# A change to a kernel

A Trainium2 kernel in Tile. Each change is traced through the code before it is run; then its result is given, and at the end why.

## The inputs

From the reference program:

~~~python
D_MODEL = 1024
BATCH = 1
SEQ = 512
DEPTH = 2
HEAD_DIM = 64
A_Q_HEADS = 8
A_KV_HEADS = 2
A_BLOCK = 128
WINDOW = 128
ROPE_THETA = 10000.0
B_HEADS = 8
GRID_W = 64
NA_MAX_KH = 8
NA_KW = 16
NA_QBLOCK_W = 16
NA_SPAN_W = 2 * NA_KW
A_Q_DIM = A_Q_HEADS * HEAD_DIM
A_KV_DIM = A_KV_HEADS * HEAD_DIM
B_DIM = B_HEADS * HEAD_DIM
ATTN_IN = A_Q_DIM + 2 * A_KV_DIM + 3 * B_DIM
ATTN_OUT = A_Q_DIM + B_DIM
SSM_D_INNER = 2 * D_MODEL
SSM_HEAD_DIM = 64
SSM_HEADS = SSM_D_INNER // SSM_HEAD_DIM
SSM_GROUPS = 8
SSM_STATE = 128
SSM_CONV = 5
SSM_CHUNK = 128
SSM_CONV_DIM = SSM_D_INNER + 2 * SSM_GROUPS * SSM_STATE
SSM_IN = SSM_D_INNER + SSM_CONV_DIM + 2 * SSM_HEADS
D_FF = 4 * D_MODEL
DN_ALPHA = (2 * DEPTH) ** 0.25
DN_BETA = (8 * DEPTH) ** -0.25
LN_EPS = 1e-5
RMS_EPS = 1e-5
NEG_INF = -1e30
N_ATTN_LAYERS = (DEPTH + 1) // 2
N_SSM_LAYERS = DEPTH // 2
kernel_name = "hybrid_window_natten_ssd_encoder"
_drawn_inputs = setup_inputs
def setup_inputs(seed: int = 0) -> dict:
    key = jax.random.key(seed)
    ks = jax.random.split(key, 20)
    f32 = jnp.float32
    nrm = lambda k, shp, sc: jax.random.normal(k, shp, f32) * sc
    dt0 = jnp.exp(jax.random.uniform(ks[9], (N_SSM_LAYERS, 2 * SSM_HEADS), f32,
                                     jnp.log(1e-3), jnp.log(1e-1)))
    return {
        "x": nrm(ks[0], (BATCH, SEQ, D_MODEL), 1.0),
        "attn_w_in": nrm(ks[1], (N_ATTN_LAYERS, D_MODEL, ATTN_IN), D_MODEL ** -0.5),
        "attn_sink": nrm(ks[2], (N_ATTN_LAYERS, A_Q_HEADS), 1.0),
        "attn_rpb": nrm(ks[3], (N_ATTN_LAYERS, B_HEADS, 2 * NA_MAX_KH - 1, 2 * NA_KW - 1), 0.1),
        "attn_w_out": nrm(ks[4], (N_ATTN_LAYERS, ATTN_OUT, D_MODEL), ATTN_OUT ** -0.5 * DN_BETA),
        "ssm_w_in": nrm(ks[5], (N_SSM_LAYERS, D_MODEL, SSM_IN), D_MODEL ** -0.5),
        "ssm_conv_w": nrm(ks[6], (N_SSM_LAYERS, SSM_CONV, SSM_CONV_DIM), SSM_CONV ** -0.5),
        "ssm_conv_b": nrm(ks[7], (N_SSM_LAYERS, SSM_CONV_DIM), 0.02),
        "ssm_dt_bias": dt0 + jnp.log(-jnp.expm1(-dt0)),
        "ssm_A_log": jnp.log(jax.random.uniform(ks[10], (N_SSM_LAYERS, 2, SSM_HEADS), f32, 1.0, 16.0)),
        "ssm_D": 1.0 + nrm(ks[11], (N_SSM_LAYERS, SSM_HEADS), 0.05),
        "ssm_norm_w": 1.0 + nrm(ks[12], (N_SSM_LAYERS, SSM_D_INNER), 0.05),
        "ssm_w_out": nrm(ks[13], (N_SSM_LAYERS, SSM_D_INNER, D_MODEL), SSM_D_INNER ** -0.5 * DN_BETA),
        "mlp_w1": nrm(ks[14], (DEPTH, D_MODEL, D_FF), D_MODEL ** -0.5),
        "mlp_w2": nrm(ks[15], (DEPTH, D_FF, D_MODEL), D_FF ** -0.5 * DN_BETA),
        "ln1_g": 1.0 + nrm(ks[16], (DEPTH, D_MODEL), 0.05),
        "ln1_b": nrm(ks[17], (DEPTH, D_MODEL), 0.02),
        "ln2_g": 1.0 + nrm(ks[18], (DEPTH, D_MODEL), 0.05),
        "ln2_b": nrm(ks[19], (DEPTH, D_MODEL), 0.02),
    }
def setup_inputs(seed=0):
    import zlib
    import numpy as np
    out = dict(_drawn_inputs(seed))
    spreads = {}
    factors = {'attn_sink': 8.0,
     'attn_rpb': 8.0,
     'ssm_conv_b': 5.224,
     'ssm_D': 6.158,
     'ssm_norm_w': 3.328}
    for name, (base, spread) in spreads.items():
        noise = np.random.default_rng([zlib.crc32(name.encode()), seed]).standard_normal(out[name].shape)
        drawn = base * np.exp(spread * noise) if base else spread * noise
        out[name] = __import__('jax').numpy.asarray(drawn.astype(out[name].dtype))
    for name, factor in factors.items():
        out[name] = (out[name] * factor).astype(out[name].dtype)
    return out
~~~

## The kernel

This version passes the check below. Parts that the changes do not touch are left out, as marked.

~~~python
from contextlib import ExitStack
import numpy as np
import concourse.bass as bass
import concourse.tile as tile
from concourse import mybir
from concourse._compat import with_exitstack
F32 = mybir.dt.float32
F32R = mybir.dt.float32r
AF = mybir.ActivationFunctionType
ALU = mybir.AluOpType
PSUM = bass.MemoryType.PSUM
DRAM = bass.MemoryType.DRAM
P = 128
T = 512
D = 1024
NT = T // P
KD = D // P
# ... lines 18 to 23 left out
G = 8
# ... lines 25 to 33 left out
class Weights:
# ... lines 35 to 42 left out
        self.at = 0
    def prepare(self, after=(), between=None):
# ... lines 45 to 52 left out
        raw = pool.tile([P, 1024], F32, name="w_raw")
# ... lines 54 to 71 left out
    def pop(self):
        return self.ready.pop(0) if self.ready else self.next()
    def next(self, after=()):
        while len(self.ready) < self.ahead + 1 and self.at < len(self.sources):
            self.prepare(after)
        return self.ready.pop(0)
# ... lines 78 to 87 left out
def tile_encoder_trunk(ctx: ExitStack, tc: tile.TileContext, a: dict, out: bass.AP, stop=None):
    nc = tc.nc
    PE, ACT, DVE, POOL = nc.tensor, nc.scalar, nc.vector, nc.gpsimd
    const = ctx.enter_context(tc.tile_pool(name="const", bufs=1))
# ... lines 92 to 105 left out
    def bc(ap, shape):
        return ap.broadcast_to(shape)
# ... lines 108 to 130 left out
    with tc.tile_pool(name="xload", bufs=KD) as xload:
# ... lines 132 to 156 left out
    ac_tok = const.tile([P, NT, 64], F32)
    wdec = const.tile([P, NT, 64], F32)
# ... lines 159 to 169 left out
        PE.matmul(ps, lhs_h, rhs_h, start=first, stop=False)
        PE.matmul(ps, lhs_h, rhs_l, start=False, stop=False)
        PE.matmul(ps, lhs_l, rhs_h, start=False, stop=last)
    def project(ps, chunk, xh, xl, cols=slice(0, T), m=P):
# ... lines 174 to 183 left out
    def run(steps):
        for _ in steps:
            pass
    def split_out(src, hi, lo):
        ACT.activation(hi, src, AF.Copy)
        return DVE.tensor_tensor(lo, src, hi.bitcast(F32), op=ALU.subtract)
    def sweep_lead(yh, yl, banks, chunks, n, first=0):
# ... lines 191 to 202 left out
    class Main:
# ... lines 204 to 222 left out
        def sweep(self, yh, yl, scale_res, finish=None, begun=None, within=None, between=None):
            n = len(yh)
            for hf in range(2):
# ... lines 226 to 236 left out
                for t in range(NT):
# ... lines 238 to 243 left out
                    for p in range(pieces):
# ... lines 245 to 255 left out
                        if scale_res:
                            self.drained = DVE.scalar_tensor_tensor(r[:, pc], r[:, pc], ALPHA, ps,
                                                     op0=ALU.mult, op1=ALU.add)
                        else:
                            DVE.tensor_tensor(r[:, pc], r[:, pc], ps, op=ALU.add)
                        if finish is not None:
                            if hf == 0 and t == 0:
                                self.stats = self.lnp.tile([P, NT, 6], F32, name="stats")
                            if hf == 0:
# ... lines 265 to 267 left out
                    if finish is not None and hf == 1:
                        DVE.tensor_copy(stats[:, 0, :], self.stats[:, t, :])
                        self.norm(t, stats)
# ... lines 271 to 273 left out
        def norm(self, t, stats):
# ... lines 275 to 278 left out
            DVE.tensor_scalar(ve, mv[:, 1:2], LN_EPS, None, op0=ALU.add)
            DVE.tensor_scalar(neg, mv[:, 0:1], -1.0, None, op0=ALU.mult)
            rstd = self.tmp.tile([P, 1], F32, name="rstd")
            POOL.tensor_tensor(rstd, ve, half, op=ALU.pow)
            halves = [slice(hf * 512, hf * 512 + 512) for hf in range(2)]
            us = [self.tmp.tile([P, 512], F32, name="ln_u") for _ in halves]
            for u, cols in zip(us, halves):
                DVE.scalar_tensor_tensor(u, self.res[t][:, cols], neg, self.g[:, cols],
                                         op0=ALU.add, op1=ALU.mult)
            for u, cols in zip(us, halves):
                self.last = DVE.scalar_tensor_tensor(self.res[t][:, cols], u, rstd, self.b[:, cols],
                                                     op0=ALU.mult, op1=ALU.add),
        def new_xT(self):
            self.xT = self.x_slots.hi(), self.x_slots.lo()
        def transpose(self, t):
            ts = slice(t * P, t * P + P)
            for kk in range(KD // 4):
                ks = slice(kk * 4, kk * 4 + 4)
                ps = self.bank("t")
                for j in range(4):
                    k = kk * 4 + j
                    PE.transpose(ps[:, j * P:j * P + P], self.res[t][:, k * P:k * P + P], ident)
                ps_v = ps.rearrange("p (j t) -> p j t", j=4)
                self.turned = split_out(ps_v, self.xT[0][:, ks, ts], self.xT[1][:, ks, ts]),
        def first_tiles(self, n, m=P, then=None):
            xh, xl = rows_of(self.xT[0]), rows_of(self.xT[1])
            chunks = [weights.next(self.last) for i in range(n)]
            banks = [mm_bank() for _ in range(n)]
            ms = m if isinstance(m, tuple) else (m,) * n
            for hf in range(2):
                for i in range(n):
                    project(banks[i], chunks[i], xh, xl, slice(hf * 256, hf * 256 + 256), ms[i])
                    if hf == 0 and i in (1, 2):
                        self.transpose(i + 1)
                    if hf == 1 and then is not None:
                        then(i, banks)
            return banks
        def mlp(self, layer, ends):
            xh, xl = rows_of(self.xT[0]), rows_of(self.xT[1])
            hh, hl = rows_of(self.h_slots.hi()), rows_of(self.h_slots.lo())
            def act(ps, i):
# ... lines 320 to 323 left out
                DVE.tensor_tensor(s, r, r, op=ALU.mult)
                DVE.tensor_tensor(hl[i], s, hh[i].bitcast(F32), op=ALU.subtract)
            for q in range(4):
                first = 0
                if q == 0:
                    first = 4
                    for i, ps in enumerate(self.first_tiles(first)):
                        act(ps, i)
                for i in range(first, 8):
                    ps = mm_bank()
                    project(ps, weights.next(), xh, xl)
# ... lines 335 to 347 left out
    def attention(stack):
        ap = stack.enter_context(tc.tile_pool(name="att", bufs=1))
        wk = stack.enter_context(tc.tile_pool(name="attw", bufs=2))
# ... lines 351 to 362 left out
        DVE.tensor_scalar(nsink, sink, -1.0, None, op0=ALU.mult)
        def rope(ps):
            sw = wk.tile([P, T], F32, name="sw", bufs=1)
            for q, s in enumerate((1, 0, 3, 2)):
                ACT.activation(sw[32 * q:32 * q + 32, :], ps[32 * s:32 * s + 32, :], AF.Copy)
            r = wk.tile([P, T], F32, name="rot", bufs=1)
            DVE.tensor_tensor(r, ps, cos, op=ALU.mult)
            POOL.tensor_tensor(sw, sw, sin, op=ALU.mult)
            DVE.tensor_tensor(r, r, sw, op=ALU.add)
            return r
        def stack_q(src):
            res = []
            for e in range(2):
                s = slice(64 * e, 64 * e + 64)
                o = slice(64 - 64 * e, 128 - 64 * e)
                st = wk.tile([P, T], F32R, name="qst", bufs=5)
                ACT.activation(st[s, :], src[s, :], AF.Copy, scale=QSCALE)
                DVE.scalar_tensor_tensor(st[o, :], src[s, :], QSCALE, st[s, :].bitcast(F32),
                                         op0=ALU.mult, op1=ALU.subtract)
                res.append(st)
# ... lines 383 to 391 left out
        def proj(ps):
            return project_steps(ps, weights.next(), xh, xl)
        vb_d = dram.tile([T, 512], F32, name="vb_d")
        banks = [mm_bank() for _ in range(NT)]
        for c in range(4):
            wh, wl = weights.next()
# ... lines 398 to 410 left out
        run(proj(ka_ps))
        ka = rope(ka_ps)
        k_a = []
        for e in range(2):
            kh = ap.tile([P, T], F32R, name=f"kah{e}")
            kl = ap.tile([P, T], F32R, name=f"kal{e}")
            k_a.append(stack_k(ka, e, kh, kl))
        va_ps = mm_bank()
        run(proj(va_ps))
        vaT = wk.tile([P, T], F32, name="sw", bufs=1)
        ACT.activation(vaT, va_ps, AF.Copy)
        va = ap.tile([P, NT, P], F32)
        def prepare_a(pair, to):
            ps = mm_bank()
            yield from proj(ps)
            to["q"] = stack_q(rope(ps))
            to["k"] = k_a[pair // 2]
        def prepare_b(pair, to):
            vj = wk.tile([P, 4, 2, P], F32, name="vj", bufs=2)
# ... lines 430 to 436 left out
            bias = []
            for e in range(2):
                raw = wk.tile([P, 8, 48], F32, name="rpb", bufs=2)
                nc.sync.dma_start(out=raw.rearrange("p r w -> p (r w)"), in_=a["rpb"][2 * pair + e])
                row = []
                for ty in range(3):
                    bt = wk.tile([P, 8, 32], F32, name=f"bias{ty}", bufs=4)
                    POOL.tensor_tensor(bt, raw[:, :, NA_OFF[ty]:NA_OFF[ty] + 32],
                                       bc(nmask[:, ty:ty + 1, :], [P, 8, 32]), op=ALU.add)
                    row.append(bt)
                bias.append(row)
            to["bias"] = bias
            kps = mm_bank()
            yield from proj(kps)
            to["k"] = []
            for e in range(2):
                kh = wk.tile([P, T], F32R, name="kh", bufs=3)
                kl = wk.tile([P, T], F32R, name="kl", bufs=3)
                to["k"].append(stack_k(kps, e, kh, kl))
            qps = mm_bank()
            yield from proj(qps)
            qb = wk.tile([P, T], F32, name="rot", bufs=1)
# ... lines 459 to 461 left out
        class UnitA:
# ... lines 463 to 466 left out
            def scores(self):
# ... lines 468 to 470 left out
                rm = wk.tile([P, 2], F32, name="rm", bufs=4)
                kh, kl = env["k"]
                self.s = []
                for e in range(2):
                    s_ps = bank("s")
                    q = env["q"][e][:, n * P:n * P + P]
                    PE.matmul(s_ps[:, :w], q, kh[:, keys], start=True, stop=False)
                    PE.matmul(s_ps[:, :w], q, kl[:, keys], start=False, stop=True)
                    s = wk.tile([P, 384], F32, name="s", bufs=6)
                    DVE.tensor_tensor_reduce(s[:, :w], s_ps[:, :w], amask[:, m0:m0 + w], 1.0, NEG,
                                             ALU.add, ALU.max, rm[:, e:e + 1])
                    self.s.append(s)
                hs = slice(2 * self.pair, 2 * self.pair + 2)
                nm = wk.tile([P, 2], F32, name="nm", bufs=4)
                DVE.scalar_tensor_tensor(nm, rm, -1.0, nsink[:, hs], op0=ALU.mult, op1=ALU.min)
                es = wk.tile([P, 2], F32, name="es", bufs=4)
                DVE.tensor_tensor(es, sink[:, hs], nm, op=ALU.add)
                den = wk.tile([P, 2], F32, name="den", bufs=4)
                for e in range(2):
                    ACT.activation(self.s[e][:, :w], self.s[e][:, :w], AF.Exp, bias=nm[:, e:e + 1],
                                   accum_out=den[:, e:e + 1])
                ACT.activation(es, es, AF.Exp)
                rc = wk.tile([P, 2], F32, name="rc", bufs=4)
                DVE.tensor_tensor(den, den, es, op=ALU.add)
                DVE.reciprocal(rc, den)
                for e in range(2):
                    POOL.tensor_tensor(self.s[e][:, :w], self.s[e][:, :w], bc(rc[:, e:e + 1], [P, w]),
                                       op=ALU.mult)
            def turn(self):
                self.pt = []
                for e in range(2):
                    t_ps = bank("t") if e == 0 or self.pair == 3 else mm_bank()
                    for i in range(len(self.blocks)):
                        PE.transpose(t_ps[:, i * P:i * P + P], self.s[e][:, i * P:i * P + P], ident)
                    pt = wk.tile([P, 512], F32, name="pt", bufs=4)
                    ACT.activation(pt[:, :self.w], t_ps[:, :self.w], AF.Copy)
                    self.pt.append(pt)
                    yield
            def values(self):
# ... lines 510 to 513 left out
                for i, b in enumerate(self.blocks):
                    for e in range(2):
                        PE.matmul(o_ps[64 * e:64 * e + 64, self.n * P:self.n * P + P], va[:, b, kv:kv + 64],
# ... lines 517 to 521 left out
        class UnitB:
            def __init__(self, pair, j, env):
                self.pair, self.j, self.env = pair, j, env
            def scores(self):
                j, env = self.j, self.env
                s_ps = bank("s")
                rm = wk.tile([P, 2], F32, name="rm", bufs=4)
                nm = wk.tile([P, 2], F32, name="nm", bufs=4)
                den = wk.tile([P, 2], F32, name="den", bufs=4)
                rc = wk.tile([P, 2], F32, name="rc", bufs=4)
                s = wk.tile([P, 512], F32, name="sb", bufs=3)
                for e in range(2):
                    es = slice(256 * e, 256 * e + 256)
                    for i, kk in enumerate(env["k"][e]):
                        PE.matmul(s_ps[:, es], env["q"][e][:, j * P:j * P + P],
                                  kk.rearrange("p (r c) -> p r c", c=64)[:, :, NA_START[j]:NA_START[j] + 32],
                                  start=(i == 0), stop=(i == 1))
                for e in range(2):
                    es = slice(256 * e, 256 * e + 256)
                    DVE.tensor_tensor_reduce(
                        s[:, es], s_ps[:, es], env["bias"][e][NA_TYPE[j]].rearrange("p r c -> p (r c)"),
                        1.0, NEG, ALU.add, ALU.max, rm[:, e:e + 1])
                DVE.tensor_scalar(nm, rm, -1.0, None, op0=ALU.mult)
                for e in range(2):
                    es = slice(256 * e, 256 * e + 256)
                    ACT.activation(s[:, es], s[:, es], AF.Exp, bias=nm[:, e:e + 1], accum_out=den[:, e:e + 1])
                DVE.reciprocal(rc, den)
                s_v = s.rearrange("p (e k) -> p e k", e=2)
                POOL.tensor_tensor(s_v, s_v, bc(rc.unsqueeze(2), [P, 2, 256]), op=ALU.mult)
                self.s = s
            def turn(self):
                t_ps = bank("t")
                for i in range(4):
                    PE.transpose(t_ps[:, i * P:i * P + P], self.s[:, i * P:i * P + P], ident)
                self.pt = wk.tile([P, 512], F32, name="pt", bufs=4)
                ACT.activation(self.pt, t_ps, AF.Copy)
                yield
                yield
            def values(self):
# ... lines 561 to 565 left out
                for kt in range(2):
                    for e in range(2):
                        PE.matmul(o_v[64 * e:64 * e + 64, :, 16 * j:16 * j + 16],
# ... lines 569 to 574 left out
        envs = [{} for _ in range(8)]
        preparations = [prepare_a(i // 2, envs[i]) if i % 2 == 0 else prepare_b(i // 2, envs[i])
                        for i in range(8)]
        yh, yl = [], []
        oh, ol = [], []
        begun = {}
        def first_sweep():
            begun["banks"] = [mm_bank() for _ in range(NT)]
            begun["gen"] = sweep_lead(yh, yl, begun["banks"], 4, 8)
            yield from begun["gen"]
        run(preparations[0])
        v_ps = bank("s")
        for c in range(NT):
            PE.transpose(v_ps[:, c * P:c * P + P], vaT[:, c * P:c * P + P], ident)
        ACT.activation(va.rearrange("p c d -> p (c d)"), v_ps, AF.Copy)
        run(preparations[1])
# ... lines 591 to 598 left out
        for i in range(len(units) + lag + 1):
            p = i // 4
            if i % 4 == 0 and p < 8:
                if p + 2 < 8:
                    if filler is not None:
                        run(filler)
                    filler = preparations[p + 2]
                elif p == 6:
                    run(filler)
                    filler = first_sweep()
            def fill(slot):
                for _ in range(int(rates[p][4 * (i % 4) + slot])):
                    next(filler, None)
            if i < len(units):
                units[i].scores()
            fill(0)
            if 0 <= i - lag < len(units):
                for slot, _ in enumerate(units[i - lag].turn()):
                    fill(1 + slot)
            else:
                fill(1)
                fill(2)
            if 0 <= i - lag - 1 < len(units):
                o_ps = units[i - lag - 1].values()
                if o_ps is not None:
                    if not yh:
                        oh, ol = rows_of(slots_b.hi()), rows_of(slots_b.lo())
                    h1, h2 = oh[len(yh)], ol[len(yh)]
                    split_out(o_ps, h1, h2)
                    yh.append(h1)
                    yl.append(h2)
            fill(3)
        run(filler)
        return yh, yl, begun["banks"]
    def flat(t):
        return t.rearrange("p c h -> p (c h)")
    def step_sizes(main, ps):
        u_h = main.tmp.tile([P, T], F32, name="relu")
        ACT.activation(u_h[:64, :], ps[:64, :], AF.Identity, bias=dtb)
        dps = main.bank("t")
        for c in range(NT):
            PE.transpose(dps[:, c * 64:c * 64 + 64], u_h[:64, c * P:c * P + P], ident[:64, :64])
        u, e, w = flat(ac_tok), flat(wdec), flat(dt_tok)
        DVE.tensor_copy(u, dps[:, :256])
        DVE.scalar_tensor_tensor(e, u, -1.0, u, op0=ALU.mult, op1=ALU.max)
        pin(ACT.activation(e, e, AF.Exp, scale=-1.0))
        DVE.tensor_scalar(w, e, 1.0, None, op0=ALU.add)
        d = main.tmp.tile([P, T], F32, name="sq")[:, :256]
        DVE.scalar_tensor_tensor(d, w, -1.0, e, op0=ALU.add, op1=ALU.subtract)
        DVE.reciprocal(e, w)
        DVE.tensor_tensor(d, d, e, op=ALU.mult)
        pin(ACT.activation(w, w, AF.Ln))
        DVE.tensor_tensor(w, w, d, op=ALU.subtract)
        DVE.scalar_tensor_tensor(w, u, 0.0, w, op0=ALU.max, op1=ALU.add)
        DVE.tensor_scalar(flat(ac_tok), w, 1.0e-37, None, op0=ALU.max)
        pin(ACT.activation(flat(ac_tok), flat(ac_tok), AF.Ln))
        DVE.tensor_tensor(wdec, dt_tok, bc(an.unsqueeze(1), [P, NT, 64]), op=ALU.mult)
    pinned = []
    def pin(ins):
        if pinned:
            in_order(ins, pinned[-1])
        pinned.append(ins)
    def ssd(stack, main, banks, finish):
        xh, xl = rows_of(main.xT[0]), rows_of(main.xT[1])
        late = stack.enter_context(tc.tile_pool(name="ssdl", bufs=2))
        wk = stack.enter_context(tc.tile_pool(name="ssdw", bufs=2))
        bank = banks_of(stack, {"y": 2, "aux": 2})
        dmask = late.tile([P, 2, P], F32, name="dmask", bufs=1)
# ... lines 667 to 675 stand in the diff
                PE.matmul(cps[0:32, cs], a_tok[:, c, 0:32], trif, start=True, stop=True)
                PE.matmul(cps[32:64, cs], a_tok[:, c, 32:64], trib, start=True, stop=True)
            acT = wk.tile([P, T], F32, name="e", bufs=6)
            acT = acT[:64, :]
            ACT.activation(acT, cps[:64, :], AF.Copy)
            nc.sync.dma_start(out=ac_d, in_=acT)
            tps = bank("aux")
            for c in range(NT):
                PE.matmul(tps[:, c * 64:c * 64 + 32], trif, a_tok[:, c, 0:32], start=True, stop=True)
                PE.matmul(tps[:, c * 64 + 32:c * 64 + 64], trib, a_tok[:, c, 32:64], start=True, stop=True)
            PE.matmul(tps[:, 256:], ones, a_tok.rearrange("p c h -> p (c h)"), start=True, stop=True)
            DVE.tensor_tensor(flat(ac_tok), flat(ac_tok), tps[:, :256], op=ALU.subtract)
            DVE.tensor_tensor(flat(wdec), flat(ac_tok), tps[:, 256:], op=ALU.add)
            tot = tps[:, 256:].rearrange("p (c d h) -> p c d h", d=2, h=32)
            for s in range(2):
                for d in range(2):
                    DVE.tensor_copy(cdec[:, s, d, :], tot[:, 2 - s if d else 1 + s, d, :])
        def dt_exps():
            wd = wdec.rearrange("p c h -> p (c h)")
            pin(ACT.activation(wd, wd, AF.Exp))
            cd = cdec.rearrange("p s d h -> p (s d h)")
            pin(ACT.activation(cd, cd, AF.Exp))
        def conv(ps, i, name, bufs):
            acc = wk.tile([P, T], F32, name=name, bufs=bufs)
            ACT.activation(acc, ps, AF.Identity, bias=cb_[:, i:i + 1], scale=cw[:, i, 2:3])
            for k, lo_o, lo_i, n in ((0, 2, 0, T - 2), (1, 1, 0, T - 1), (3, 0, 1, T - 1), (4, 0, 2, T - 2)):
                DVE.scalar_tensor_tensor(acc[:, lo_o:lo_o + n], ps[:, lo_i:lo_i + n], cw[:, i, k:k + 1],
                                         acc[:, lo_o:lo_o + n], op0=ALU.mult, op1=ALU.add)
            return acc
# ... lines 705 to 712 stand in the diff
            tiles[key] = conv(ps, i, name, bufs)
        def spare():
            def pairs(name, bufs, n):
                return [wk.tile([P, T], F32R, name=name, bufs=bufs) for _ in range(n)]
            yield pairs("bt", 2, 1) + pairs("ct", 2, 1)
            yield pairs("xs", 4, 2)
            for _ in range(2):
                t = wk.tile([P, 2, T], F32R, name="r", bufs=2)
                yield t[:, 0, :], t[:, 1, :]
            for _ in range(1):
                t = wk.tile([P, 2, T], F32R, name="tb", bufs=2)
                yield t[:, 0, :], t[:, 1, :]
# ... lines 725 to 732 stand in the diff
                zs = [banks[3]] if g == 0 else []
                for j in range(len(zs), 2):
# ... lines 735 to 793 stand in the diff
                PE.transpose(ps[:, c * P:c * P + P], src[:, c * P:c * P + P], ident)
            t = wk.tile([P, NT, P], F32, name=name, bufs=1)
            if dve:
                DVE.tensor_copy(t.rearrange("p c f -> p (c f)"), ps)
            else:
                ACT.activation(t.rearrange("p c f -> p (c f)"), ps, AF.Copy)
            return t
        def scaled(g, ys):
            qs = []
            for j in range(2):
                q = late.tile([P, T], F32, name=f"q{j}", bufs=1)
                ACT.activation(q, ys[j], AF.Square)
                qs.append(q)
            DVE.tensor_tensor(qs[0], qs[0], qs[1], op=ALU.add)
            yield
            sps = bank("aux")
            if g + 1 < G:
                for c in range(NT):
                    PE.matmul(sps[32 * c:32 * c + 32, :P], ones[:, :32], qs[0][:, c * P:c * P + P],
                              start=True, stop=True)
                sums = late.tile([P, T], F32, name="q1", bufs=1)[:, :P]
                ACT.activation(sums, sps[:, :P], AF.Copy)
                yield
                sps = bank("aux")
                PE.transpose(sps[:, :P], sums, ident)
                sums = sps[:, :P].rearrange("p (c r) -> p c r", c=NT)[:, :, 0]
            else:
                for c in range(NT):
                    PE.matmul(sps[:, c:c + 1], qs[0][:, c * P:c * P + P], ones[:, 0:1], start=True, stop=True)
                sums = sps[:, :NT]
            rstd = late.tile([P, NT], F32, name="rstd", bufs=2)
            DVE.tensor_scalar(rstd, sums, 1.0 / 256.0, RMS_EPS, op0=ALU.mult, op1=ALU.add)
            POOL.tensor_tensor(rstd, rstd, bc(half, [P, NT]), op=ALU.pow)
            row = late.tile([P, T], F32, name="q1", bufs=1)
            yield
            if g + 1 < G:
                tps = bank("aux")
                PE.transpose(tps[:NT, :P], rstd, ident)
                rt = late.tile([P, T], F32, name="q0", bufs=1)[:NT, :P]
# ... lines 833 to 838 stand in the diff
                row = bank("y")
                for c in range(NT):
                    PE.matmul(row[:, c * P:c * P + P], wide[:, c, :], ident, start=True, stop=True)
            for j, y in enumerate(ys):
                DVE.scalar_tensor_tensor(y, y, nw[:, 2 * g + j:2 * g + j + 1], row, op0=ALU.mult, op1=ALU.mult)
# ... lines 844 to 877 stand in the diff
                    c = i + 1 - d
                    s = c - 1 if d == 0 else 2 - c
# ... lines 880 to 902 stand in the diff
                PE.matmul(cps[:, cs], bt[:, cs], ct[:, cs], start=True, stop=True)
            cb = late.tile([P, NT, P], F32, name="cb", bufs=1)
# ... lines 905 to 937 stand in the diff
                for d in range(2):
                    c = s if d == 0 else 3 - s
                    for j in range(2):
                        PE.matmul(ps[:, d * 256 + j * P:d * 256 + j * P + P], b_tok[:, c, :],
                                  xw[j, d][:, c - d, :, :].rearrange("p h e -> p (h e)"),
                                  start=True, stop=True)
                pv = late.tile([P, 2, 4, 64], F32, name=f"pv{s}", bufs=1)
                pf = pv.rearrange("p d h e -> p (d h e)")
                if s == 0:
                    ACT.activation(pf, ps, AF.Copy)
                else:
                    POOL.tensor_tensor(pv, prev[-1],
                                       bc(cdec[:, s - 1, :, 4 * g:4 * g + 4].unsqueeze(3), [P, 2, 4, 64]),
# ... lines 951 to 987 stand in the diff
        return out[t * P:(t + 1) * P, :]
    def store_halves(main, t):
        for hf in range(2):
            cols = slice(hf * 512, hf * 512 + 512)
            nc.sync.dma_start(out=out_rows(t)[:, cols], in_=main.res[t][:, cols])
    def body():
        with ExitStack() as st:
            yh, yl, begun = attention(st)
        x2_d = dram.tile([T, D], F32, name="x2_d")
        with ExitStack() as st:
            main = Main(st, 0, a["x"], slots_a, slots_b)
            main.more_weights(4, 68)
            main.load_ln(0)
            if stop == "attn":
                main.sweep(yh, yl, True, lambda t: nc.sync.dma_start(out=out_rows(t), in_=main.res[t]), begun)
                main.fewer_weights()
                return
            main.sweep(yh, yl, True, begun=begun, **main.overlapped())
            if stop == "mlp0":
                main.mlp(0, {"finish": lambda t: nc.sync.dma_start(out=out_rows(t), in_=main.res[t])})
                main.fewer_weights()
                return
            main.mlp(0, main.overlapped(
                lambda t: nc.sync.dma_start(out=x2_d[t * P:(t + 1) * P, :], in_=main.res[t])))
            banks = main.first_tiles(4, (64, P, P, P),
                                     lambda i, ps: step_sizes(main, ps[0]) if i == 1 else None)
            main.fewer_weights()
        yh, yl = [], []
        begun = []
        def split_y(y, pool_hi, pool_lo):
            split_out(y, pool_hi, pool_lo)
            yh.append(pool_hi)
            yl.append(pool_lo)
# ... lines 1021 to 1035 stand in the diff
            main.load_ln(2)
            main.more_weights(1, 9)
            yp = tc.tile_pool(name="yh", bufs=1)
            ypool = yp.__enter__()
            hs = rows_of(ypool.tile([P, KD, T], F32R, name="y_hi"))
            ls = rows_of(ypool.tile([P, KD, T], F32R, name="y_lo"))
            def split_again():
                yh[:] = yh[1:9] + hs
                yl[:] = yl[1:9] + ls
                for i, k in enumerate(SO_ORDER[8:]):
                    in_order(split_out(ys[k], hs[i], ls[i]), main.drained)
            if stop == "ssm":
                main.sweep(yh, yl, True, lambda t: nc.sync.dma_start(out=out_rows(t), in_=main.res[t]), begun)
                yp.__exit__(None, None, None)
                main.fewer_weights()
                return
            main.sweep(yh, yl, True, begun=begun, between=split_again, **main.overlapped())
# ... lines 1053 to 1057 left out
    with tc.manual_schedule(engines={mybir.EngineType.PE}):
# ... lines 1059 to 1067 left out
def _constants():
# ... lines 1069 to 1080 left out
    for j in (0, 1, 3):
# ... lines 1082 to 1084 left out
        nm.append(np.where((kc >= cs) & (kc < cs + 16), 0.0, NEG))
# ... lines 1086 to 1091 left out
def _layout(v):
# ... lines 1093 to 1106 left out
    wz, wx, wb, wc = (ws[:, i:i + n].reshape(D, G, n // G).transpose(1, 0, 2)
                      for i, n in ((0, 2048), (2048, 2048), (4096, 1024), (5120, 1024)))
    cols = [wb[0], wc[0], wz[0], wx[0], wb[1], wc[1], wx[1]]
    for g in range(1, G - 1):
        cols += [wb[g + 1], wc[g + 1], wz[g], wx[g + 1]]
    cols += [wz[G - 1]]
    o["w_ssm"] = _f1(np.concatenate(cols, 1))
    wo = v["ssm_w_out"][0].reshape(16, P, D)
    o["w_so"] = np.concatenate([_f2(w.reshape(2 * D, D))[8 * h:8 * h + 8] for h, w in enumerate((wo, wo[list(SO_ORDER)]))])
# ... lines 1116 to 1151 left out
~~~

## The check

Each version is built for the chip and then run in the instruction-level simulator with its race detector on. The run must end, and the outputs must be finite and agree with the reference within bounds. A version can fail by a data race, a semaphore race, a deadlock, NaN or inf, wrong values, a read of memory that it has not written, or a refusal by the build. The simulator fills memory that was never written with NaN and refuses most reads of bytes that still belong to an earlier tile. Tile gives a tile its slot at its first write; tiles of one tag take their slots in the order in which the code first writes them, while other ready work may be reordered; a deadlock over slots is found when the kernel is built. The race detector takes semaphore waits and drains, with what follows from them, as order. Queue order serves between TensorE's matmuls and transposes, except in the row-tile case below; on another engine it does not order a compute instruction's write after an earlier compute instruction's read, whatever the distance. It also counts as data races, when nothing orders them, two engines on one PSUM bank and 32-partition quadrant, reads included; two matmuls from different row tiles of one tiling mode into one bank and quadrant; and two Pool instructions in which different Q7 cores both read or both write the same 16 partitions, the cores being counted from each operand's start partition. A wait on an engine's compute instruction covers its earlier compute instructions. Most reads of SBUF or PSUM bytes last written under another tensor's name are refused, padding included.

## Change 1, to the kernel above

~~~diff
--- before.py
+++ after.py
@@ -667,9 +667,8 @@
         nc.sync.dma_start(out=dmask, in_=a["c_dmask"].rearrange("p (d l) -> p d l", d=2))
         ac_d = dram.tile([64, T], F32, name="ac_d")
         rs_d = dram.tile([G, T], F32, name="rs_d")
-        def dt_sums(fill):
+        def dt_sums():
             a_tok = wdec
-            fill(12)
             cps = bank("aux")
             for c in range(NT):
                 cs = slice(c * P, c * P + P)
@@ -705,8 +704,22 @@
         full = [P, NT, P]
         y_tiles = []
         tiles = {}
-        def silu(ap):
-            pin(ACT.activation(ap, ap, AF.Silu))
+        at = [0]
+        tasks = []
+        def due():
+            while tasks and tasks[0][0] <= at[0]:
+                tasks.pop(0)[2]()
+        def later(step, fn):
+            tasks.append((step, len(tasks) and max(t[1] for t in tasks) + 1, fn))
+            tasks.sort(key=lambda t: t[:2])
+        def fill_to(n):
+            while at[0] < n:
+                due()
+                next(steps, None)
+                at[0] += 1
+            due()
+        def silu(key):
+            pin(ACT.activation(tiles[key], tiles[key], AF.Silu))
         def convolved(i, name, bufs, key):
             ps = mm_bank()
             yield from project_steps(ps, weights.next(), xh, xl)
@@ -725,8 +738,13 @@
             yield pairs("e", 6, 2)
             yield pairs("z", 2, 2)
             yield [late.tile([P, T], F32R, name="m", bufs=3) for _ in range(2)]
+        def gate(g, j, ps):
+            z = wk.tile([P, T], F32, name="z", bufs=2)
+            pin(ACT.activation(z, ps, AF.Silu))
+            tiles["z", g, j] = z
         def stream():
             for g in range(G):
+                base = 16 + 48 * g
                 if 0 < g < G - 1:
                     yield from convolved(16 + g + 1, "bt", 2, ("b", g + 1))
                     yield from convolved(24 + g + 1, "ct", 2, ("c", g + 1))
@@ -735,59 +753,60 @@
                     zs.append(mm_bank())
                     yield from project_steps(zs[j], weights.next(), xh, xl)
                 for j in range(2):
-                    z = wk.tile([P, T], F32, name="z", bufs=2)
-                    pin(ACT.activation(z, zs[j], AF.Silu))
-                    tiles["z", g, j] = z
+                    later(base + (0 if g == 0 else 33 if g < G - 1 else 19), lambda g=g, j=j, ps=zs[j]: gate(g, j, ps))
                 if g == 0:
                     for j in range(2):
                         yield from convolved(j, "xs", 4, ("x", 0, j))
-                        silu(tiles["x", 0, j])
+                        later(at[0] + 6, lambda j=j: silu(("x", 0, j)))
                     yield from convolved(17, "bt", 2, ("b", 1))
                     yield from convolved(25, "ct", 2, ("c", 1))
                 if g + 1 < G:
-                    silu(tiles["b", g + 1])
-                    silu(tiles["c", g + 1])
+                    for n in "bc":
+                        later(base + (41 if g == 0 else 34), lambda n=n, g=g: silu((n, g + 1)))
                     for j in range(2):
                         yield from convolved(2 * (g + 1) + j, "xs", 4, ("x", g + 1, j))
-                        silu(tiles["x", g + 1, j])
+                        later(base + (38, 46)[j], lambda j=j, g=g: silu(("x", g + 1, j)))
             yield from finish(y_tiles, spare())
-        def decay_inner(g, hs):
-            es = []
-            for h in hs:
-                hf = 4 * g + h
-                r = wk.tile([P, 2, T], F32, name="r", bufs=2)
+        es = {}
+        rs = {}
+        def decay_inner(g, h, load, mask, exp, total):
+            hf = 4 * g + h
+            v = {}
+            def loads():
+                v["r"] = wk.tile([P, 2, T], F32, name="r", bufs=2)
                 for d in range(2):
-                    nc.sync.dma_start(out=r[:, d, :],
+                    nc.sync.dma_start(out=v["r"][:, d, :],
                                       in_=ac_d[32 * d + hf:32 * d + hf + 1, :].partition_broadcast(P))
-                e = wk.tile([P, NT, P], F32, name="e", bufs=6)
-                x = wk.tile([P, 2, NT, P], F32, name="tb", bufs=2)
-                POOL.tensor_tensor(x, r.rearrange("p d (c l) -> p d c l", c=NT),
+            def masks():
+                v["x"] = wk.tile([P, 2, NT, P], F32, name="tb", bufs=2)
+                POOL.tensor_tensor(v["x"], v["r"].rearrange("p d (c l) -> p d c l", c=NT),
                                    bc(dmask.unsqueeze(2), [P, 2, NT, P]), op=ALU.add)
-                def exps(x=x, e=e, hf=hf):
-                    for d in range(2):
-                        for c in range(NT):
-                            pin(ACT.activation(x[:, d, c, :], x[:, d, c, :], AF.Exp,
-                                               bias=ac_tok[:, c, 32 * d + hf:32 * d + hf + 1]))
-                    POOL.tensor_tensor(e, x[:, 0], x[:, 1], op=ALU.add)
-                if g > 0:
-                    exps()
-                else:
-                    first_exps.append(exps)
-                es.append(e)
-            return es
-        def decay_rows(g):
-            rs = []
-            for j in range(2):
-                r2 = late.tile([P, 2, 384], F32, name="r2", bufs=3)
+            def exps(d, c):
+                pin(ACT.activation(v["x"][:, d, c, :], v["x"][:, d, c, :], AF.Exp,
+                                   bias=ac_tok[:, c, 32 * d + hf:32 * d + hf + 1]))
+            def sums():
+                es[g, h] = wk.tile([P, NT, P], F32, name="e", bufs=6)
+                POOL.tensor_tensor(es[g, h], v["x"][:, 0], v["x"][:, 1], op=ALU.add)
+            later(load, loads)
+            later(mask, masks)
+            for i in range(8):
+                later(exp + i // 2, lambda i=i: exps(i // NT, i % NT))
+            later(total, sums)
+        def decay_rows(g, j, load, exp):
+            r2 = []
+            def loads():
+                r2.append(late.tile([P, 2, 384], F32, name="r2", bufs=3))
                 for d in range(2):
                     for q in range(2):
                         row = 32 * d + 4 * g + 2 * j + q
                         c0 = P - P * d
-                        nc.sync.dma_start(out=r2[64 * q:64 * q + 64, d, :],
+                        nc.sync.dma_start(out=r2[0][64 * q:64 * q + 64, d, :],
                                           in_=ac_d[row:row + 1, c0:c0 + 384].partition_broadcast(64))
-                pin(ACT.activation(r2, r2, AF.Exp))
-                rs.append(r2)
-            return rs
+            def exps():
+                pin(ACT.activation(r2[0], r2[0], AF.Exp))
+                rs[g, j] = r2[0]
+            later(load, loads)
+            later(exp, exps)
         def to_tok(src, name, dve=False):
             ps = bank("aux")
             for c in range(NT):
@@ -833,6 +852,7 @@
                 ACT.activation(rt, tps[:NT, :P], AF.Copy)
                 nc.sync.dma_start(out=rs_d[g].rearrange("(c l) -> c l", c=NT), in_=rt)
                 nc.sync.dma_start(out=row, in_=rs_d[g:g + 1, :].partition_broadcast(P))
+                yield
             else:
                 wide = late.tile([P, NT, P], F32, name="q0", bufs=1)
                 ACT.activation(wide, bc(rstd.unsqueeze(2), full), AF.Copy)
@@ -844,34 +864,49 @@
             y_tiles.extend(ys)
         y_big = slots_b.hi(F32), slots_b.lo(F32)
         steps = stream()
-        first_exps = []
-        at = [0]
-        def fill(n):
-            for _ in range(n):
-                next(steps, None)
-            at[0] += n
-        def fill_to(n):
-            fill(max(0, n - at[0]))
         for i, (col, name) in enumerate(((16, "bt"), (24, "ct"))):
             tiles[name[0], 0] = conv(banks[1 + i], col, name, 2)
-        dt_sums(fill)
         for name in "bc":
-            silu(tiles[name, 0])
-        es = decay_inner(0, range(2))
+            later(3, lambda name=name: silu((name, 0)))
+        fill_to(12)
+        dt_sums()
+        later(30, dt_exps)
+        for g in range(G):
+            o = 16 + 48 * g
+            if g == 0:
+                for h in range(4):
+                    decay_inner(0, h, 15 + 5 * h, 20 + 5 * h, 31 + 4 * h, 36 + 4 * h)
+                decay_rows(0, 0, 30, 47)
+                decay_rows(0, 1, 31, 48)
+                decay_inner(1, 0, 37, 42, 49, 55)
+                decay_inner(1, 1, 41, 46, 64, 69)
+            else:
+                n = 4 if g == 1 else 0
+                decay_rows(g, 1, o - 6, o + 1 + n)
+                for h in range(2):
+                    decay_inner(g, 2 + h, o - 7 + 4 * h, o + 5 * h + n, o + 6 + 5 * h + n, o + 11 + 5 * h + n)
+                    if g + 1 < G:
+                        decay_inner(g + 1, h, o + 7 + 5 * h + n, o + 12 + 5 * h + n, o + 17 + 5 * h + n, o + 22 + 5 * h + n)
+            if g + 1 < G and g > 0 or g == 0:
+                decay_rows(g + 1, 0, o + 20, o + 31) if g > 0 else decay_rows(1, 0, 55, 69)
         ys = None
         for g in range(G):
-            times = iter(tuple(352 + n for n in (1, 4, 6, 7, 9, 14, 16, 20, 25, 28, 32, 32, 33, 41)) if g == G - 1 else
-                         (9, 21, 25, 37, 44, 50, 52, 54, 58, 58, 60, 62, 62, 64) if g == 0 else
-                         [16 + 48 * g + n for n in (0, 0, 4, 6, 12, 22, 23, 27, 33, 34, 38, 41, 42, 46)])
+            o = 16 + 48 * g
+            times = iter([o + n for n in (
+                (0, 5, 8, 16, 28, 29, 30, 32, 35, 36, 39, 41, 42, 44, 46, 48) if g == 0 else
+                (0, 0, 3, 5, 12, 16, 18, 19, 22, 27, 30, 31, 35, 39, 40, 45))])
             def wait():
                 fill_to(next(times))
-            def inner(j):
-                ms = []
-                for h in (2 * j, 2 * j + 1):
-                    m = late.tile([P, NT, P], F32, name="m", bufs=3)
-                    DVE.tensor_tensor(m, cb, es[h], op=ALU.mult)
-                    ms.append(m)
-                return ms
+            def inner(h):
+                m = late.tile([P, NT, P], F32, name="m", bufs=3)
+                DVE.tensor_tensor(m, cb, es.pop((g, h)), op=ALU.mult)
+                ms.append(m)
+            def weighted(j, d):
+                t = late.tile([P, 3, 2, 64], F32, name=f"xw{j}{d}", bufs=1)
+                hd = 32 * d + 4 * g + 2 * j
+                DVE.tensor_tensor(t, x_tok[j][:, d:d + 3, :].rearrange("p c (h e) -> p c h e", h=2),
+                                  bc(wdec[:, d:d + 3, hd:hd + 2].unsqueeze(3), [P, 3, 2, 64]), op=ALU.mult)
+                xw[j, d] = t
             def from_states(j, d):
                 ops_ = bank("y")
                 for i in range(3):
@@ -880,23 +915,30 @@
                     PE.matmul(ops_[:, i * P:i * P + P],
                               prev[s][:, d, 2 * j:2 * j + 2, :].rearrange("p h e -> p (h e)"),
                               ct[:, c * P:c * P + P], start=True, stop=True)
-                DVE.tensor_tensor(rs[j][:, d, :], ops_[:, :384], rs[j][:, d, :], op=ALU.mult)
+                r = rs[g, j]
+                DVE.tensor_tensor(r[:, d, :], ops_[:, :384], r[:, d, :], op=ALU.mult)
             def within(j):
                 yps = bank("y")
                 for c in range(NT):
                     cs = slice(c * P, c * P + P)
                     for e in range(2):
                         PE.matmul(yps[64 * e:64 * e + 64, cs], x_tok[j][:, c, 64 * e:64 * e + 64],
-                                  ms[j][e][:, c, :], start=True, stop=True)
+                                  ms[2 * j + e][:, c, :], start=True, stop=True)
                 y = y_big[g // 4][:, 2 * (g % 4) + j, :]
                 DVE.scalar_tensor_tensor(y, xs[j], dsk[:, 2 * g + j:2 * g + j + 1], yps,
                                          op0=ALU.mult, op1=ALU.add)
-                POOL.tensor_tensor(y[:, P:], y[:, P:], rs[j][:, 0, :], op=ALU.add)
-                POOL.tensor_tensor(y[:, :384], y[:, :384], rs[j][:, 1, :], op=ALU.add)
+                r = rs.pop((g, j))
+                POOL.tensor_tensor(y[:, P:], y[:, P:], r[:, 0, :], op=ALU.add)
+                POOL.tensor_tensor(y[:, :384], y[:, :384], r[:, 1, :], op=ALU.add)
+                def gated(g=g):
+                    DVE.tensor_tensor(y, y, tiles.pop(("z", g, j)), op=ALU.mult)
+                later(at[0] + 5, gated)
                 return y
+            if g > 0:
+                norm = scaled(g - 1, ys)
+                later(o + 7, lambda norm=norm: next(norm))
             wait()
             bt, ct = tiles.pop(("b", g)), tiles.pop(("c", g))
-            xs = []
             cps = bank("aux")
             for c in range(NT):
                 cs = slice(c * P, c * P + P)
@@ -905,33 +947,21 @@
             DVE.tensor_copy(cb, cps.rearrange("p (c l) -> p c l", c=NT))
             wait()
             b_tok = to_tok(bt, "btok", dve=True)
-            if g == 0:
-                fill_to(25)
-                dt_exps()
-                es += decay_inner(0, range(2, 4))
-                for exps in first_exps:
-                    exps()
-                rs = decay_rows(0)
-            ms = [inner(0)]
+            xs = []
             x_tok = []
             xw = {}
+            ms = []
             for j in range(2):
                 wait()
                 xs.append(tiles.pop(("x", g, j)))
                 x_tok.append(to_tok(xs[j], f"xtok{j}"))
                 for d in range(2):
-                    t = late.tile([P, 3, 2, 64], F32, name=f"xw{j}{d}", bufs=1)
-                    hd = 32 * d + 4 * g + 2 * j
-                    DVE.tensor_tensor(t, x_tok[j][:, d:d + 3, :].rearrange("p c (h e) -> p c h e", h=2),
-                                      bc(wdec[:, d:d + 3, hd:hd + 2].unsqueeze(3), [P, 3, 2, 64]), op=ALU.mult)
-                    xw[j, d] = t
+                    later(at[0] + 1, lambda j=j, d=d: weighted(j, d))
+            for _ in range(2):
+                wait()
+                if g > 0:
+                    next(norm)
             prev = []
-            wait()
-            if g > 0:
-                norm = scaled(g - 1, ys)
-                next(norm)
-                next(norm)
-                es += decay_inner(g, range(2, 4))
             for s in range(3):
                 wait()
                 ps = bank("aux")
@@ -951,37 +981,33 @@
                                        op=ALU.mult)
                     DVE.tensor_tensor(pf, pf, ps, op=ALU.add)
                 prev.append(pv)
-            if g + 1 < G:
-                next_es = decay_inner(g + 1, range(2))
+            for h in range(3):
+                later(at[0] + 1 + h, lambda h=h: inner(h))
+            wait()
+            if g > 0:
+                next(norm)
+                later(at[0] + 10, lambda norm=norm: run(norm))
             wait()
             from_states(0, 0)
             wait()
             from_states(0, 1)
-            if g > 0:
-                next(norm)
-            ms.append(inner(1))
             wait()
             ys = [within(0)]
-            if g + 1 < G:
-                next_rs = decay_rows(g + 1)
+            later(at[0] + 1, lambda: inner(3))
             wait()
-            if g > 0:
-                run(norm)
             from_states(1, 0)
             wait()
             from_states(1, 1)
             wait()
             ys.append(within(1))
-            for j in range(2):
-                DVE.tensor_tensor(ys[j], ys[j], tiles.pop(("z", g, j)), op=ALU.mult)
-            if g + 1 < G:
-                es, rs = next_es, next_rs
         norm = scaled(G - 1, ys)
+        fill_to(at[0] + 7)
         next(norm)
-        fill(12)
+        fill_to(at[0] + 6)
         next(norm)
-        fill(4)
+        fill_to(at[0] + 5)
         run(norm)
+        fill_to(at[0] + 80)
         run(steps)
         return y_tiles
     def out_rows(t):
@@ -1021,15 +1047,15 @@
         def first_sweep(y_tiles, spare):
             hs, ls = rows_of(slots_a.hi()), rows_of(slots_a.lo())
             split_y(y_tiles[0], *next(spare))
-            for i in range(8):
-                split_y(y_tiles[1 + i], hs[i], ls[i])
             begun.extend([mm_bank() for _ in range(NT)])
             for n, _ in enumerate(sweep_lead(yh, yl, begun, 8, 16)):
-                if n >= 12 and n % 4 == 0 and len(yh) < min(16, len(y_tiles)):
-                    split_y(y_tiles[len(yh)], *next(spare))
+                if n % 3 == 0 and len(yh) < min(16, len(y_tiles)):
+                    i = len(yh)
+                    split_y(y_tiles[i], *((hs[i - 1], ls[i - 1]) if i < 9 else next(spare)))
                 yield
         with ExitStack() as st:
-            with tc.manual_schedule(engines={mybir.EngineType.PE, mybir.EngineType.Activation, mybir.EngineType.DVE}):
+            E = mybir.EngineType
+            with tc.manual_schedule(engines={E.PE, E.Activation, E.DVE, E.Pool}):
                 ys = ssd(st, main, banks, first_sweep)
         with ExitStack() as st:
             main = Main(st, 1, x2_d, slots_b, slots_a)
~~~

### Trace

1. The hunks in order.
- `dt_sums()` loses its `fill(12)`; the "aux" banks, `ac_d`, `wdec` and `ac_tok` stay.
- `at`, `tasks`, `due`, `later` and `fill_to` form a step-driven queue; `silu` now takes a key.
- `gate(g, j, ps)` moves the Silu of z out of `stream()`, so the mm banks of z are read later; tag "z" (2 slots).
- `decay_inner` and `decay_rows` split into load, mask, exp and sum tasks; tags "r", "tb", "e", "r2".
- `scaled` gets one more `yield` on the `g + 1 < G` path.
- The main loop gets a new task table and 16 waits per group; `inner`, `weighted` and `gated` become tasks.
- The tail becomes `fill_to` of +7, +6, +5 and +80.
- `first_sweep` splits y tiles at `n % 3 == 0`; Pool joins the manual schedule.

2. The step clock. `fill_to` makes one `next(steps, None)` per step. The body of `project_steps` is left out, but the constants fix its length: a middle group has six projections (b, c, two z, two x) and `base` advances by 48, so eight steps each. Check on group 0: z takes calls 0–7, x(0,0) 8–15, and its conv is emitted on call 16. Its Silu is due at `at[0] + 6` = 22, and the third wait pops it at 16 + 8 = 24. x(0,1) gives 24, 30 and 32. The counts agree.

3. The middle groups. Group g starts at call 8 + 48g, which is `base - 8`. b ends at `base`, c at `base + 8`, z0 at +16, z1 at +24, x0 at +32, x1 at +40. Silu of b and c at +34, x0 at +38, x1 at +46 all follow their convs. The next group pops b at its offset 0 (this base + 48) and x at +51 and +53, so each key exists.

4. Could late binding pick a wrong g or j? `gate`, the Silus and `weighted` bind by default arguments. `inner` reads the current `g`, `cb` and `ms`; its calls fall at 1 to 3 steps after wait nine, and at 1 after `within(0)`, inside the same group. `gated` binds `g=g`, while `y` and `j` are locals of `within`. That closes.

5. `ys` before the norm. In group 0 `within(1)` is at 64, so `gated` is due at 69; the first `next(norm)` is due at `o + 7` = 71. Later groups: 45 + 5 is offset 2 of the next group, again before 7. At the end, 397 + 5 = 402 precedes 404. From group 1 on, the z tile read there was gated at `base + 33` or, in group 7, +19, before `within(0)` + 5 = `base + 40`; group 0's gates are due at 16, earlier still. Closed.

6. `es` for group 0. Sums at 36, 40, 44 and 48; `inner(0..2)` follow wait nine (16 + 35 = 51), at 52 to 54. Sums come earlier. `rs[0, 0]` is written at 47 and read by `from_states` at 16 + 39 = 55. For group 1 the row task at 55 and 69 precedes `from_states` at 94. Closed.

7. PSUM banks with the delayed `gate`. The two tags of `bank` in `ssd` are `{"y": 2, "aux": 2}`, each filled by 512-column F32 tiles, one 2 KiB bank each. The Trainium skill's PSUM page gives 8 banks per partition, so at most four are left for `mm_bank()`. `begun.extend([mm_bank() for _ in range(NT)])` needs four live together, so there are four.

8. A middle trip. z0, z1, x0, x1 occupy four banks. The next b begins on call `base + 40` and takes a freed bank; the gates are emitted at `base + 33`, before it. On group 0, gates are due at 16. No instruction later than the reuse is needed. Closed.

9. The last trip. Calls used: seven projections in group 0 (56), six groups of six (288), two z in group 7 (16): 360 in all. z(7,0) is complete at 352, z(7,1) at 360. On call 360 the stream queues both gates with `later(base + ... 19)`, so at 352 + 19 = 371, then goes straight into `finish(y_tiles, spare())`. Before the change the two Silus were emitted right there, before `finish`.

10. So does `first_sweep` write a z bank before step 371? On call 360 it splits y 0, takes four mm tiles and starts `sweep_lead`. Two of the four banks were those of x(7,0) and x(7,1), whose convs are emitted. The other two still hold z(7,0) and z(7,1), whose readers do not exist yet. The body of `sweep_lead` is left out. Its pace follows from the caller: 16 k tiles times four banks is 64 steps of one matmul triple. The old `n >= 12 and n % 4 == 0` rule supplies y 14 at n = 52 and y 15 at n = 56, which fits four steps per k. With banks inner, the third bank is first written on call 362; with two k inside each bank, on call 364.

11. What stands between that write and the gate on the in-order engines? TensorE and Activation are in manual order. Banks inner: the write on call 362 waits for the release of a z bank, so for a gate on Activation. At 352 + 12 = 364 `next(norm)` emits `PE.matmul(sps[32 * c:...` behind it, then `ACT.activation(sums, sps[:, :P], AF.Copy)`. That copy precedes the gate of 371 in Activation order. TensorE waits for the gate, the gate for the copy, the copy for matmuls behind the blocked one. The cycle closes.

12. The other order of the sweep. The write on call 364 comes after the norm matmuls. At 352 + 18 = 370 state s = 0 emits its matmuls and `ACT.activation(pf, ps, AF.Copy)`, one step before the gates. TensorE is blocked since 364, and the copy cannot run. The same cycle follows.

13. Could another free bank break it? Step 7 leaves none, since "y" and "aux" hold theirs to the end of `ssd`. Could Activation pass the copy? `manual_schedule(engines={E.PE, E.Activation, E.DVE, E.Pool})` keeps its order, and the Trainium skill calls the ScalarE queue strict FIFO. The suspicion stands.

14. The tail of the sweep. `run(norm)` extends `y_tiles` to 16 at step 397 + 7 + 6 + 5 = 415. Call 415 is n = 55, and the next split falls at n = 57, while k = 14 is due at n = 56. Whether `sweep_lead` waits for a short `yh` is in the lines left out, so nothing is concluded from this beyond added risk.

15. Remaining places. Pool operands in `masks`, `sums` and the `y` additions are SBUF tiles, so legal. `v["r"]` is written at load, five or more steps before its mask. The row DMAs read `ac_d` after `dt_sums` writes it at step 12, the first load being at 15.

16. Weighing. The cycle over the z banks of the last group needs only bank capacity, the 371 due step and the manual order, so it holds on every schedule and would be found when the kernel is built. The point at n = 56 depends on unseen code. The forecast is a deadlock over PSUM slots.

Verdict before the run: it deadlocks (chance of passing: 17 in 100).

### Result

The version deadlocked.

~~~text
DeadlockException: Deadlock detected!
Tile r_5723 (needed by I-5724, InstDMACopy from kernel.py::778) is waiting for a slot of tag 'r' (without tag= or offset=, a tile's tag is its name) of pool 'ssdw' (bufs=2); all of that tag's slots are held by r_5620, r_5646.
Tile tb_5644 (needed by I-5645, InstTensorTensor from kernel.py::782) is waiting for a slot of tag 'tb' (without tag= or offset=, a tile's tag is its name) of pool 'ssdw' (bufs=2); all of that tag's slots are held by tb_5570, tb_5618.
Tile r2_5921 (needed by I-5922, InstDMACopy from kernel.py::803) is waiting for a slot of tag 'r2' (without tag= or offset=, a tile's tag is its name) of pool 'ssdl' (bufs=3); all of that tag's slots are held by r2_5649, r2_5660, r2_5879.
Tile w_raw_6085 (needed by I-6088, InstDMACopy from kernel.py::58) is waiting for a slot of tag 'w_raw' (without tag= or offset=, a tile's tag is its name) of pool 'w' (bufs=4); all of that tag's slots are held by w_raw_5750, w_raw_5827, w_raw_5899, w_raw_6008.
Tile aux_5848 (needed by I-5849, InstMatmult from kernel.py::971) is waiting for a slot of tag 'aux' (without tag= or offset=, a tile's tag is its name) of pool 'ps_aux' (bufs=2); all of that tag's slots are held by aux_5795, aux_5812.
If the tiles on a line above must be live at the same time, raise bufs= for their tag or give some of them another tag.
  line 1174, in kernel: with tile.TileContext(nc, schedule_with_timeline_sim=True) as tc:
~~~

## Trying a fix

The message's two "tb" holders are group 0's heads 0 and 1. tb_5644 is head 2, whose mask is queued at 30, while head 0's sum, its slot's last use, is queued at 36. Both are Pool instructions, and the change puts Pool in manual order. Head 3 (35 before 40) and group 1's heads (42 before 44, 46 before 48) repeat it; the "r" and "aux" lines follow. Each mask must come after the sum two heads back. More "tb" slots would need unproved space. Step 11 finds the same slip in group 7's gates: 371 becomes 360. A hidden order fault is mended too: in group 0 `weighted(0, d)` runs at 25, but `dt_exps` exponentiates `wdec` only at 30.

~~~diff
--- before.py
+++ after.py
@@ -754,5 +754,5 @@
                     yield from project_steps(zs[j], weights.next(), xh, xl)
                 for j in range(2):
-                    later(base + (0 if g == 0 else 33 if g < G - 1 else 19), lambda g=g, j=j, ps=zs[j]: gate(g, j, ps))
+                    later(base + (0 if g == 0 else 33 if g < G - 1 else 8), lambda g=g, j=j, ps=zs[j]: gate(g, j, ps))
                 if g == 0:
                     for j in range(2):
@@ -876,9 +876,9 @@
             if g == 0:
                 for h in range(4):
-                    decay_inner(0, h, 15 + 5 * h, 20 + 5 * h, 31 + 4 * h, 36 + 4 * h)
+                    decay_inner(0, h, 15 + 5 * h, (20, 25, 37, 41)[h], 31 + 4 * h, 36 + 4 * h)
                 decay_rows(0, 0, 30, 47)
                 decay_rows(0, 1, 31, 48)
-                decay_inner(1, 0, 37, 42, 49, 55)
-                decay_inner(1, 1, 41, 46, 64, 69)
+                decay_inner(1, 0, 37, 45, 49, 55)
+                decay_inner(1, 1, 41, 49, 64, 69)
             else:
                 n = 4 if g == 1 else 0
@@ -957,5 +957,5 @@
                 x_tok.append(to_tok(xs[j], f"xtok{j}"))
                 for d in range(2):
-                    later(at[0] + 1, lambda j=j, d=d: weighted(j, d))
+                    later(max(at[0] + 1, 31), lambda j=j, d=d: weighted(j, d))
             for _ in range(2):
                 wait()
~~~

Masks at 37, 41, 45 and 49 follow sums at 36, 40, 44 and 48 and still precede their exps at 39, 43, 49 and 64. The last gates come right after call 360, before the sweep's third bank. `weighted` then reads exponentiated `wdec`, well before the state matmuls at 46. No tile is added. The remaining risk is the left-out `sweep_lead` with a short `yh`, and the weight preparation under manual Pool order; the trace reached scheduling, which speaks for the former. Chance of passing: 70 in 100.

The patched version passed the check.

The run confirms that the three hunks together are enough; the patched version was not run on a chip. For "tb" it is a cure: Pool stays in manual order, and four masks move 3 to 7 steps later, so fewer steps are left before their Exps. No run tested the gate at 360 or the `weighted` hunk alone. That the gates precede the sweep's third bank rests on the left-out `sweep_lead`.

## Why change 1 failed

The case is decided by the two slots of "tb" (`bufs=2` in `masks`) together with the manual order of Pool: when both slots are taken, a write that needs a slot cannot stand before the slot's last reader on the same engine. The old kernel also wrote the masks of heads 2 and 3 before `first_exps` ran, but Pool was outside `manual_schedule`, so the sums could move ahead.

The mended `weighted` line has a rule of its own: an in-place Exp serves only the reads emitted after it. The old kernel called `dt_exps()` before its first `xw` tile.

On a chip. The build stops while the instructions are being ordered, so no program exists and nothing reaches a chip.

The trace in hindsight. The outcome was forecast rightly, but by a wrong cause. Steps 9 to 13 decided it, with z banks read at 371; the build had already stuck at the mask of step 30, and no mm tile appears in the message. Step 16's forecast of a deadlock over PSUM slots missed, since "tb" is a tag of SBUF tiles. The omission is in steps 6 and 15: sums were compared with `inner`, and masks with their loads, but the masks never with the sums over two "tb" slots. Nor was `weighted`, due at 25 for j = 0 of group 0, compared with `dt_exps`, due at 30; the deadlock would have hidden those wrong values. Step 4 is wrong on one point: the lambda of `weighted` binds only `j` and `d`, and `weighted` reads `g`, `x_tok` and `xw` when it runs. That does no harm, since it runs within its own group. The z-bank cycle was never tested alone: it rests on the left-out `mm_bank` and `sweep_lead`, and the patched version makes the last gates due at 360. The failing result does not settle step 14's doubt about the sweep, but the patched version keeps the same split rule and tail and passes, so the doubt was unfounded.

To carry over. When an engine joins the manual schedule, list for each tag the step of every slot's last reader and of the first write that reuses the slot. With two slots, the third tile's write must be emitted after the last reader of one of the two tiles that hold the slots, when both run on that engine. When they run on different engines in manual order, look for a cycle through the instructions between them. When a call becomes a queued task, compare its step also with every in-place write of what it reads.
